# A change to a kernel

A Trainium2 kernel in Tile. Each change is traced through the code before it is run; then its result is given, and at the end why.

## The inputs

From the reference program:

~~~python
D_MODEL = 1024
BATCH = 1
SEQ = 512
DEPTH = 2
N_MIXERS = 2
EPS = 1e-6
LRU_WIDTH = 1280
LRU_BLOCKS = 10
LRU_BLOCK_W = LRU_WIDTH // LRU_BLOCKS
LRU_CONV = 4
LRU_C = 8.0
N_HEADS = 16
HEAD_DIM = 64
N_KV = 4
GROUP = N_HEADS // N_KV
N_BRANCH = 3
CMP_BLOCK = 32
CMP_STRIDE = 16
CMP_HIDDEN = 256
SEL_BLOCK = 64
N_SELECT = 8
WINDOW = 512
Q_BLOCK = 64
FORCED_BONUS = 1e4
NEG = -1e30
Q_COLS = N_HEADS * HEAD_DIM
KV_COLS = 2 * N_KV * HEAD_DIM
NSA_IN = Q_COLS + N_BRANCH * KV_COLS + N_BRANCH * N_HEADS
D_FF = 3072
FFN_CONV = 3
kernel_name = "hybrid_rglru_nsa_convffn"
_drawn_inputs = setup_inputs
def setup_inputs(seed: int = 0) -> dict:
    key = jax.random.key(seed)
    ks = iter(jax.random.split(key, 32))
    n_a = len(range(0, DEPTH, N_MIXERS))
    n_b = len(range(1, DEPTH, N_MIXERS))
    def nrm(shape, scale):
        return jax.random.normal(next(ks), shape, jnp.float32) * scale
    def gain(shape):
        return 1.0 + nrm(shape, 0.05)
    x = nrm((BATCH, SEQ, D_MODEL), 1.0)
    lru_norm_g = gain((n_a, D_MODEL))
    lru_w_in = nrm((n_a, D_MODEL, 2 * LRU_WIDTH), D_MODEL ** -0.5)
    lru_conv_w = nrm((n_a, LRU_CONV, LRU_WIDTH), LRU_CONV ** -0.5)
    lru_conv_b = nrm((n_a, LRU_WIDTH), 0.02)
    lru_gate_w = nrm((n_a, 2, LRU_BLOCKS, LRU_BLOCK_W, LRU_BLOCK_W), LRU_BLOCK_W ** -0.5)
    lru_gate_b = nrm((n_a, 2, LRU_WIDTH), 0.1)
    a_c = jax.random.uniform(next(ks), (n_a, LRU_WIDTH), jnp.float32, 0.9, 0.999)
    s = a_c ** (1.0 / LRU_C)
    lru_a_param = jnp.log(s) - jnp.log1p(-s)
    lru_w_out = nrm((n_a, LRU_WIDTH, D_MODEL), LRU_WIDTH ** -0.5)
    nsa_norm_g = gain((n_b, D_MODEL))
    nsa_w_in = nrm((n_b, D_MODEL, NSA_IN), D_MODEL ** -0.5)
    nsa_cmp_pos = nrm((n_b, 2, CMP_BLOCK, HEAD_DIM), 0.1)
    nsa_cmp_w1 = nrm((n_b, 2, CMP_BLOCK * HEAD_DIM, CMP_HIDDEN), (CMP_BLOCK * HEAD_DIM) ** -0.5)
    nsa_cmp_b1 = nrm((n_b, 2, CMP_HIDDEN), 0.02)
    nsa_cmp_w2 = nrm((n_b, 2, CMP_HIDDEN, HEAD_DIM), CMP_HIDDEN ** -0.5)
    nsa_w_out = nrm((n_b, Q_COLS, D_MODEL), Q_COLS ** -0.5)
    ffn_norm_g = gain((DEPTH, D_MODEL))
    ffn_w_in = nrm((DEPTH, D_MODEL, 2 * D_FF), D_MODEL ** -0.5)
    ffn_conv_w = nrm((DEPTH, FFN_CONV, D_FF), FFN_CONV ** -0.5)
    ffn_conv_b = nrm((DEPTH, D_FF), 0.02)
    ffn_w_out = nrm((DEPTH, D_FF, D_MODEL), D_FF ** -0.5)
    final_norm_g = gain((D_MODEL,))
    return {"x": x, "lru_norm_g": lru_norm_g, "lru_w_in": lru_w_in, "lru_conv_w": lru_conv_w,
            "lru_conv_b": lru_conv_b, "lru_gate_w": lru_gate_w, "lru_gate_b": lru_gate_b,
            "lru_a_param": lru_a_param, "lru_w_out": lru_w_out, "nsa_norm_g": nsa_norm_g,
            "nsa_w_in": nsa_w_in, "nsa_cmp_pos": nsa_cmp_pos, "nsa_cmp_w1": nsa_cmp_w1,
            "nsa_cmp_b1": nsa_cmp_b1, "nsa_cmp_w2": nsa_cmp_w2, "nsa_w_out": nsa_w_out,
            "ffn_norm_g": ffn_norm_g, "ffn_w_in": ffn_w_in, "ffn_conv_w": ffn_conv_w,
            "ffn_conv_b": ffn_conv_b, "ffn_w_out": ffn_w_out, "final_norm_g": final_norm_g}
def setup_inputs(seed=0):
    import zlib
    import numpy as np
    out = dict(_drawn_inputs(seed))
    spreads = {}
    factors = {'lru_gate_b': 3.014, 'nsa_norm_g': 2.73, 'nsa_cmp_b1': 8.0, 'ffn_conv_b': 3.863}
    for name, (base, spread) in spreads.items():
        noise = np.random.default_rng([zlib.crc32(name.encode()), seed]).standard_normal(out[name].shape)
        drawn = base * np.exp(spread * noise) if base else spread * noise
        out[name] = __import__('jax').numpy.asarray(drawn.astype(out[name].dtype))
    for name, factor in factors.items():
        out[name] = (out[name] * factor).astype(out[name].dtype)
    return out
~~~

## The kernel

This version passes the check below. Parts that the changes do not touch are left out, as marked.

~~~python
from contextlib import ExitStack
import numpy as np
import concourse.bass as bass
import concourse.bacc as bacc
import concourse.tile as tile
from concourse import mybir
from concourse.bass_utils import run_bass_kernel_spmd
F32 = mybir.dt.float32
F32R = mybir.dt.float32r
AF = mybir.ActivationFunctionType
ALU = mybir.AluOpType
AX = mybir.AxisListType
NEG = -1e30
NT = 512
KD = 8
# ... lines 16 to 22 stand in the diff
SLOPE = [2.0 ** (-0.5 * (h + 1)) for h in range(16)]
P_LRUG, P_NSAG, P_FFNG, P_FING = 0, 8, 16, 32
P_CW, P_CB, P_GB, P_AP = 40, 80, 90, 110
# ... lines 26 to 33 stand in the diff
    c[:, C_ID:C_ID + 128] = np.eye(128)
    d = np.arange(512)[None] - 384 - p
    c[:, C_D:C_D + 512] = np.where(d <= 0, d, NEG)
    for i in range(4):
        t = 128 * i + p
        j = np.arange(32)[None]
        dd = np.where((16 * j + 31 <= t) & (j < 31), 16 * j + 15.5 - t, NEG)
        c[:, C_DC + 32 * i:C_DC + 32 * i + 32] = dd
    for m in range(8):
        c[:64, C_SC + m] = 0.125 / SLOPE[2 * m]
# ... lines 44 to 49 stand in the diff
        self.ctx, self.tc, self.a, self.stages = ctx, tc, a, stages
        self.nc = tc.nc
        nc = self.nc
        self.T, self.V, self.S, self.G = nc.tensor, nc.vector, nc.scalar, nc.gpsimd
        ep = lambda **k: ctx.enter_context(tc.tile_pool(**k))
# ... lines 55 to 61 stand in the diff
            gw = lambda n: (a["lru_gate"][n], 256, True)
            for n in range(NB):
                w.append((a["lru_in"][n], 1024, True))
                w.append((a["lru_in"][NB + n], 1024, True))
                if n > 0:
                    w.append(gw(n - 1))
            oa = [(a["lru_oa"][m], 128 * KA, True) for m in range(KD)]
            ob = [(a["lru_ob"][m], 128 * (NB - KA), True) for m in range(KD)]
            w += [gw(NB - 1)] + oa[:DEF] + ob[:DEF]
            for m in range(DEF, KD):
                w += [oa[m], ob[m]]
        for l in range(2):
            if l == 1 and "nsa" in self.stages:
                w += self.nsa_plan()
            if f"ffn{l}" in self.stages:
                for f in range(NF):
                    w.append((a["ffn_in"][l, f], 1024, True))
                    w.append((a["ffn_in"][l, NF + f], 1024, True))
                for m in range(KD):
                    for c in range(3):
                        w.append((a["ffn_out"][l, m, c], 1024, True))
        self.ws, self.wi, self.wd, self.wsp = w, 0, 0, 0
        self.wraw, self.wt = {}, {}
    def _dma(self, i):
        src, n, sp = self.ws[i]
        raw = self.wp.tile([128, 1024], F32, name="wraw", bufs=2)
        self.nc.sync.dma_start(raw[:, :n], src)
        self.wraw[i] = raw
    def _split(self, i):
        src, n, sp = self.ws[i]
        raw = self.wraw.pop(i)
# ... lines 93 to 95 left out
        hi = self.wp.tile([128, 1024], F32R, name="whi", bufs=3)
        lo = self.wp.tile([128, 1024], F32R, name="wlo", bufs=3)
# ... lines 98 to 100 left out
    def w(self):
        i = self.wi
        self.wi += 1
        while self.wd < min(i + DMA, len(self.ws)):
            self._dma(self.wd)
            self.wd += 1
        while self.wsp < min(i + 1 + SPL, len(self.ws)):
            with self.tc.high_priority(offset=HP):
                self._split(self.wsp)
            self.wsp += 1
        return self.wt.pop(i)
    def mm3(self, ps, wh, wl, xh, xl, first, last):
        mm = self.T.matmul
        mm(ps, wh, xh, start=first, stop=False)
        mm(ps, wh, xl, start=False, stop=False)
        mm(ps, wl, xh, start=False, stop=last)
    def proj(self, ps, w, xs, ks, nk=KD, M=128, off=0):
        hi, lo = w
        for j, k in enumerate(ks):
            xh, xl = xs[k]
            sl = slice(j * M, (j + 1) * M)
            self.mm3(ps, hi[:, sl], lo[:, sl], xh, xl, k == 0, k == nk - 1)
    def tact(self, out, in_, func, **k):
        ins = self.S.activation(out, in_, func, **k)
        ins = getattr(ins, "ins", ins)
        grp = {AF.Tanh: AF.Sigmoid}.get(func, func)
        if grp == self.tgrp:
            deps = self.tins[:1]
        else:
            deps, self.tins, self.tgrp = self.tins, [], grp
        for d in deps:
            self.tc.add_manual_dep(ins, d, mybir.DependencyInfo(
                mybir.DependencyClass.NoSync, mybir.DependencyReason.DATA), reason="table order")
        self.tins.append(ins.name)
    def norm_begin(self, gcol):
        self.gcol = gcol
        self.ssum = self.np_.tile([128, NT], F32, name="ssum", bufs=1)
        self.xs = [None] * KD
# ... lines 139 to 142 left out
    def norm_split(self, k):
        x = self.x[k]
        g = self.prm[:, self.gcol + k:self.gcol + k + 1]
        xh = self.cp.tile([128, NT], F32R, name=f"xh{k}")
        xl = self.cp.tile([128, NT], F32R, name=f"xl{k}")
        self.S.activation(xh, x, AF.Copy, scale=g)
        self.V.scalar_tensor_tensor(xl, x, g, xh.bitcast(F32), op0=ALU.mult, op1=ALU.subtract)
        self.xs[k] = (xh, xl)
    def norm_sq(self, k):
        x = self.x[k]
        if k == 0:
            self.S.activation(self.ssum, x, AF.Square)
        else:
# ... lines 156 to 175 stand in the diff
        self.rbc = self.np_.tile([128, NT], F32, name="rbc", bufs=1)
        self.S.activation(self.rbc, ps, AF.Copy)
    def start(self):
        nc, a = self.nc, self.a
        self.prm = self.cp.tile([128, P_END], F32, name="prm")
        self.cst = self.cp.tile([128, C_END], F32, name="cst")
        self.x = [self.cp.tile([128, NT], F32, name=f"x{k}") for k in range(KD)]
        self.plan()
        self.tins, self.tgrp = [], None
        self.mhalf = self.cp.tile([128, 4], F32, name="mhalf")
        self.V.memset(self.mhalf, -0.5)
        warm = self.cp.tile([128, 4], F32, name="warm")
        self.S.activation(warm, self.mhalf, AF.Copy)
        nc.scalar.dma_start(self.prm, a["prm"])
# ... lines 190 to 194 left out
        nc.scalar.dma_start(self.cst, a["cst"])
        self.ident = self.cst[:, C_ID:C_ID + 128]
# ... lines 197 to 216 left out
                self.ffn(int(s[-1]))
        self.final()
    def resid(self, m, ps, last=True):
        self.V.tensor_add(self.x[m], ps, self.x[m])
        if last:
            if m == 0:
# ... lines 223 to 229 stand in the diff
            if raw:
                self.V.tensor_copy(o, self.x[k])
            else:
                self.V.scalar_tensor_tensor(o, self.x[k], self.prm[:, P_FING + k:P_FING + k + 1],
                                            self.rbc, op0=ALU.mult, op1=ALU.mult)
            (self.nc.scalar if k % 2 else self.nc.sync).dma_start(self.a["out"][k], o)
    def lru(self):
        S, V, G, T, prm = self.S, self.V, self.G, self.T, self.prm
# ... lines 238 to 245 stand in the diff
            def project(d, n):
                d[n] = acc.tile([128, NT], F32, name="acc")
                self.proj(d[n], self.w(), self.xs, range(KD))
            def yev(n):
                y[n] = hp.tile([128, NT], F32R, name=f"hh{n}").bitcast(F32)
                V.tensor_mul(y[n], py[n], self.rbc)
            def conv(n):
                xr = p.tile([128, NT], F32, name="xr")
                V.tensor_mul(xr, px[n], self.rbc)
                xc[n] = p.tile([128, NT], F32, name="xc", bufs=3)
                S.activation(xc[n], xr, AF.Identity, scale=col(P_CW + 30 + n), bias=col(P_CB + n))
                for k in (2, 1, 0):
                    d = 3 - k
                    V.scalar_tensor_tensor(xc[n][:, d:], xr[:, :NT - d], col(P_CW + 10 * k + n),
                                           xc[n][:, d:], op0=ALU.mult, op1=ALU.add)
                ch = p.tile([128, NT], F32R, name="ch")
                cl = p.tile([128, NT], F32R, name="cl")
                S.activation(ch, xc[n], AF.Copy)
                V.tensor_sub(cl, xc[n], ch.bitcast(F32))
                xcs[n] = (ch, cl)
            def gate_mm(n):
                hi, lo = self.w()
                pg[n] = []
                for j in range(2):
                    ps = acc.tile([128, NT], F32, name="pg", bufs=2)
                    sl = slice(128 * j, 128 * j + 128)
# ... lines 272 to 284 left out
            def sqrts(ns):
                for n in ns:
                    sq[n] = p.tile([128, NT], F32, name="sqr", bufs=5)
# ... lines 288 to 315 left out
            def burst(ns):
# ... lines 317 to 319 left out
                for j, n in enumerate(ns):
# ... lines 321 to 324 left out
            for n in range(NB):
                project(py, n)
                if n > 0:
                    conv(n - 1)
                if n > 1:
                    gate_act(n - 2)
                    if n - 2 in last:
                        burst(last[n - 2])
                tick()
                project(px, n)
# ... lines 335 to 341 stand in the diff
            def outp(ps, ks):
                hi, lo = self.w()
                for j, k in enumerate(ks):
                    sl = slice(j * 128, j * 128 + 128)
                    self.mm3(ps, hi[:, sl], lo[:, sl], *hy[k], k == 0, k == NB - 1)
            conv(NB - 1)
# ... lines 348 to 350 left out
            while late:
# ... lines 352 to 355 left out
            while late:
                tick()
            po = {}
            for m in range(DEF):
                po[m] = acc.tile([128, NT], F32, name="acc")
                outp(po[m], range(KA))
            for m in range(DEF):
                outp(po[m], range(KA, NB))
                self.resid(m, po[m])
            for m in range(DEF, KD):
                po[m] = acc.tile([128, NT], F32, name="acc")
# ... lines 367 to 369 left out
    def softplus(self, hp):
        V, S = self.V, self.S
        t = lambda nm: hp.tile([128, NB], F32, name="sp_" + nm)
        z, nz, mx, ab, ex = t("z"), t("nz"), t("mx"), t("ab"), t("ex")
        V.tensor_scalar(z, self.prm[:, P_AP:P_AP + NB], -1.0, None, op0=ALU.mult)
        V.tensor_scalar(mx, z, 0.0, None, op0=ALU.max)
        V.scalar_tensor_tensor(ab, z, -1.0, z, op0=ALU.mult, op1=ALU.max)
        self.tact(ex, ab, AF.Exp, scale=-1.0)
        d, q, q2, po = t("d"), t("q"), t("q2"), t("po")
        V.tensor_scalar(d, ex, 2.0, None, op0=ALU.add)
        V.reciprocal(d, d)
        V.tensor_mul(q, ex, d)
        V.tensor_mul(q2, q, q)
        V.tensor_scalar(po, q2, 2.0 / 17.0, 2.0 / 15.0, op0=ALU.mult, op1=ALU.add)
        for k in (13, 11, 9, 7, 5, 3, 1):
            V.tensor_mul(po, po, q2)
            V.tensor_scalar(po, po, 2.0 / k, None, op0=ALU.add)
        V.tensor_mul(po, po, q)
        V.tensor_add(po, po, mx)
        sp = hp.tile([128, 2, NB], F32, name="sp")
        V.tensor_scalar(sp[:, 0], po, 4.0, None, op0=ALU.mult)
        V.tensor_scalar(sp[:, 1], po, -8.0, None, op0=ALU.mult)
        return sp
    def ffn(self, l):
        S, V, prm = self.S, self.V, self.prm
        col = lambda c: prm[:, c:c + 1]
# ... lines 396 to 408 stand in the diff
                V.tensor_mul(ar, pa, self.rbc)
                t = p.tile([128, NT], F32, name="t")
                c = P_FW + 72 * l + f
                S.activation(t, ar, AF.Identity, scale=col(c + 48), bias=col(P_FB + 24 * l + f))
                for k in (1, 0):
                    d = 2 - k
                    V.scalar_tensor_tensor(t[:, d:], ar[:, :NT - d], col(c + 24 * k), t[:, d:],
                                           op0=ALU.mult, op1=ALU.add)
                self.tact(t, t, AF.Gelu_apprx_tanh)
                b = p.tile([128, NT], F32, name="b")
                V.tensor_mul(b, pb, self.rbc)
# ... lines 420 to 422 left out
                S.activation(hh, b, AF.Copy)
                V.tensor_sub(hl, b, hh.bitcast(F32))
                h.append((hh, hl))
            for m in range(KD):
                ps = acc.tile([128, NT], F32, name="acc")
                for c in range(3):
                    self.proj(ps, self.w(), h, range(8 * c, 8 * c + 8), nk=NF)
# ... lines 430 to 450 stand in the diff
            Kch = kp.tile([128, 4, 32], F32R, name="Kch")
# ... lines 452 to 483 stand in the diff
                self.proj(ps, self.w(), self.xs, range(KD))
                return ps
            def q_tile(m):
                ps = project()
                qn = qp.tile([128, NT], F32, name="qn", bufs=1)
                V.scalar_tensor_tensor(qn, ps, cst[:, C_SC + m:C_SC + m + 1], self.rbc,
                                       op0=ALU.mult, op1=ALU.mult)
                qa = qp.tile([128, NT], F32R, name="qa")
                qb = qp.tile([128, NT], F32R, name="qb")
                S.activation(qa[:64], qn[:64], AF.Copy)
                S.activation(qb[64:], qn[64:], AF.Copy)
                V.tensor_sub(qa[64:], qn[:64], qa[:64].bitcast(F32))
                V.tensor_sub(qb[:64], qn[64:], qb[64:].bitcast(F32))
                Q[2 * m], Q[2 * m + 1] = qa, qb
            def k_tile(br, j):
                ps = project()
                kn = qp.tile([128, NT], F32, name="qn", bufs=1)
                V.tensor_mul(kn, ps, self.rbc)
                for gg in range(2):
                    g = 2 * j + gg
                    src = kn[64 * gg:64 * gg + 64]
                    for o in (gg, 1 - gg):
                        S.activation(K2h[g][64 * o:64 * o + 64, br], src, AF.Copy)
# ... lines 507 to 512 stand in the diff
                xh, xl = self.xs[k]
                sl = slice(48 * k, 48 * k + 48)
                self.mm3(pg[:48], hi[:, sl], lo[:, sl], xh, xl, k == 0, k == 7)
# ... lines 516 to 678 stand in the diff
                oh, ol = oT[g]
                S.activation(oh[:, :, qs], Ou, AF.Copy)
                V.tensor_sub(ol[:, :, qs], Ou, oh[:, :, qs].bitcast(F32))
            def outp(hf, m):
                ps = newacc()
                hi, lo = self.w()
                for j in range(4):
                    sl = slice(128 * j, 128 * j + 128)
                    oh, ol = oT[2 * hf + j // 2]
                    self.mm3(ps, hi[:, sl], lo[:, sl], oh[:, j % 2], ol[:, j % 2], j == 0, j == 3)
                self.resid(m, ps, last=(hf == 1))
            fill = [lambda m=m: q_tile(m) for m in (2, 3)]
# ... lines 691 to 706 stand in the diff
                outp(1, m)
def body(tc, a, stages=("lru", "ffn0", "nsa", "ffn1")):
    with ExitStack() as ctx:
        Trunk(ctx, tc, a, stages).run()
def pack(inputs):
    f = {k: np.asarray(v) for k, v in inputs.items()}
    kt = lambda w, m: w.reshape(-1, 128, m, 128).transpose(2, 1, 0, 3)
    c = np.ascontiguousarray
    col = lambda v: v.reshape(-1, 128).T
    d = {}
    d["x"] = c(f["x"][0].T.reshape(8, 128, 512))
    prm = [col(f["lru_norm_g"][0]), col(f["nsa_norm_g"][0]), col(f["ffn_norm_g"][0]),
           col(f["ffn_norm_g"][1]), col(f["final_norm_g"])]
    prm += [col(f["lru_conv_w"][0, k]) for k in range(4)]
    prm += [col(f["lru_conv_b"][0])]
    prm += [col(f["lru_gate_b"][0, j]) for j in range(2)]
    prm += [col(f["lru_a_param"][0])]
    prm += [col(f["ffn_conv_w"][l, k]) for l in range(2) for k in range(3)]
    prm += [col(f["ffn_conv_b"][l]) for l in range(2)]
    prm += [col(f["nsa_cmp_b1"][0, j]) for j in range(2)]
    for kv in range(2):
        for par in range(2):
# ... lines 729 to 740 left out
    kv = 1024 + 512 * np.arange(3)
# ... lines 742 to 746 left out
    w1 = f["nsa_cmp_w1"][0].reshape(2, 4, 4, 128, 256)
    d["cmp_w1"] = c(w1.transpose(0, 1, 3, 2, 4)).reshape(2, 4, 128, 1024)
    w2 = f["nsa_cmp_w2"][0].reshape(2, 2, 128, 64)
    w2 = np.concatenate([w2, w2], 3)
# ... lines 751 to 767 left out
~~~

## The check

Each version is built for the chip and then run in the instruction-level simulator with its race detector on. The run must end, and the outputs must be finite and agree with the reference within bounds. A version can fail by a data race, a semaphore race, a deadlock, NaN or inf, wrong values, a read of memory that it has not written, or a refusal by the build. The simulator fills memory that was never written with NaN and refuses most reads of bytes that still belong to an earlier tile. Tile gives a tile its slot at its first write; tiles of one tag take their slots in the order in which the code first writes them, while other ready work may be reordered; a deadlock over slots is found when the kernel is built.

## Change 1, to the kernel above

~~~diff
--- before.py
+++ after.py
@@ -16,7 +16,8 @@
 NB = 10
 NF = 24
 SPL, DMA = 2, 4
-NP = 11
+NP = 10
+NO, NTB, LEAD, FR = 1, 3, 1, 0.55
 ORD = (3, 0, 2, 1)
 HP = 100
 KA, DEF = 8, 5
@@ -26,8 +27,8 @@
 P_FW, P_FB = 120, 264
 P_B1, P_POS = 312, 316
 P_END = 380
-C_ID, C_D, C_DC, C_SC, C_ROW, C_ONE = 0, 128, 640, 768, 776, 777
-C_END = 778
+C_ID, C_D, C_DC, C_SC, C_ROW, C_ONE, C_SL = 0, 128, 640, 768, 776, 777, 778
+C_END = 794
 def constants():
     c = np.zeros((128, C_END), np.float32)
     p = np.arange(128)[:, None]
@@ -44,6 +45,7 @@
         c[64:, C_SC + m] = 0.125 / SLOPE[2 * m + 1]
     c[:, C_ROW] = np.arange(128) >= 31
     c[:, C_ONE] = 1.0
+    c[:, C_SL:C_SL + 16] = SLOPE
     return c
 class Trunk:
     def __init__(self, ctx, tc, a, stages):
@@ -55,7 +57,6 @@
         self.cp = ep(name="cp", bufs=1)
         self.wp = ep(name="wp", bufs=3)
         self.np_ = ep(name="np", bufs=2)
-        self.misc = ep(name="misc", bufs=1, space=bass.MemoryType.PSUM)
     def plan(self):
         a, w = self.a, []
         if "lru" in self.stages:
@@ -156,20 +157,20 @@
             sq = self.np_.tile([128, NT], F32, name="sq")
             self.S.activation(sq, x, AF.Square)
             self.V.tensor_add(self.ssum, self.ssum, sq)
-    def norm_finish(self):
+    def norm_finish(self, newps):
         T, V = self.T, self.V
         for k in self.sqpend:
             self.norm_sq(k)
         self.sqpend = []
-        ps = self.misc.tile([128, NT], F32, name="mps")
+        ps = newps()
         for t in range(4):
             T.matmul(ps[:, t:t + 1], self.ssum[:, 128 * t:128 * t + 128],
                      self.cst[:, C_ONE:C_ONE + 1], start=True, stop=True)
-        v = self.np_.tile([128, 4], F32, name="nv")
+        v = self.np_.tile([128, 4], F32, name="nv", bufs=1)
         V.tensor_scalar(v, ps[:, :4], 1.0 / 1024.0, 1e-6, op0=ALU.mult, op1=ALU.add)
-        self.rtok = self.np_.tile([128, 4], F32, name="rtok")
+        self.rtok = self.np_.tile([128, 4], F32, name="rtok", bufs=1)
         self.G.tensor_tensor(self.rtok, v, self.mhalf, op=ALU.pow)
-        ps = self.misc.tile([128, NT], F32, name="mps")
+        ps = newps()
         for t in range(4):
             T.matmul(ps[:, 128 * t:128 * t + 128], self.rtok[:, t:t + 1].to_broadcast([128, 128]),
                      self.ident, start=True, stop=True)
@@ -223,7 +224,8 @@
                 self.norm_begin(self.next_g)
             self.norm_add(m, self.next_split)
     def final(self):
-        self.norm_finish()
+        with self.tc.tile_pool(name="fin_ps", bufs=2, space=bass.MemoryType.PSUM) as fp:
+            self.norm_finish(lambda: fp.tile([128, NT], F32, name="acc"))
         raw = "raw" in self.stages
         for k in range(KD):
             o = self.np_.tile([128, NT], F32, name="sq")
@@ -238,8 +240,9 @@
         with ExitStack() as s:
             hp = s.enter_context(self.tc.tile_pool(name="lru_h", bufs=1))
             p = s.enter_context(self.tc.tile_pool(name="lru_t", bufs=2))
-            acc = s.enter_context(self.tc.tile_pool(name="lru_ps", bufs=5, space=bass.MemoryType.PSUM))
+            acc = s.enter_context(self.tc.tile_pool(name="lru_ps", bufs=6, space=bass.MemoryType.PSUM))
             col = lambda c: prm[:, c:c + 1]
+            newacc = lambda: acc.tile([128, NT], F32, name="acc")
             py, px, pg = {}, {}, {}
             y, xc, xcs, r, ig, u, sq = {}, {}, {}, {}, {}, {}, {}
             hy = {}
@@ -335,7 +338,7 @@
                 if n > 0:
                     gate_mm(n - 1)
                 if n == 0:
-                    self.norm_finish()
+                    self.norm_finish(newacc)
                     self.sp = self.softplus(hp)
                 yev(n)
                 tick()
@@ -396,13 +399,13 @@
         with ExitStack() as s:
             hp = s.enter_context(self.tc.tile_pool(name=f"ffn_h{l}", bufs=1))
             p = s.enter_context(self.tc.tile_pool(name=f"ffn_t{l}", bufs=2))
-            acc = s.enter_context(self.tc.tile_pool(name=f"ffn_ps{l}", bufs=6, space=bass.MemoryType.PSUM))
+            acc = s.enter_context(self.tc.tile_pool(name=f"ffn_ps{l}", bufs=8, space=bass.MemoryType.PSUM))
             h = []
             for f in range(NF):
                 pa = acc.tile([128, NT], F32, name="acc")
                 self.proj(pa, self.w(), self.xs, range(KD))
                 if f == 0:
-                    self.norm_finish()
+                    self.norm_finish(lambda: acc.tile([128, NT], F32, name="acc"))
                 pb = acc.tile([128, NT], F32, name="acc")
                 self.proj(pb, self.w(), self.xs, range(KD))
                 ar = p.tile([128, NT], F32, name="ar")
@@ -430,21 +433,22 @@
                 self.resid(m, ps)
     def nsa_plan(self):
         a = self.a
-        w = [(a["nsa_v"][c], 1024, True) for c in range(4)]
-        w.append((a["nsa_g"], 384, True))
         i = lambda m: (a["nsa_in"][m], 1024, True)
-        w += [i(m) for m in (8, 9, 10, 11, 12, 14, 0, 1)]
-        for kv in range(2):
-            w += [(a["cmp_w1"][kv, c], 1024, False) for c in range(4)]
-        w.append((a["cmp_w2"], 512, False))
+        w = [i(m) for m in (8, 9, 10, 11)]
+        w += [(a["nsa_v"][c], 1024, True) for c in range(4)]
+        w += [(a["nsa_g"], 384, True)]
+        w += [i(m) for m in (12, 14, 0, 1)]
         w += [i(m) for m in (2, 3, 13, 15, 4, 5, 6, 7)]
         w += [(a["nsa_out"][h, m], 512, True) for h in range(2) for m in range(KD)]
         return w
     def nsa(self):
         S, V, G, T, prm, cst = self.S, self.V, self.G, self.T, self.prm, self.cst
-        tc = self.tc
+        tc, a = self.tc, self.a
         with ExitStack() as s:
             kp = s.enter_context(tc.tile_pool(name="nsa_k", bufs=1))
+            qp = s.enter_context(tc.tile_pool(name="nsa_q", bufs=3))
+            accp = s.enter_context(tc.tile_pool(name="nsa_acc", bufs=2, space=bass.MemoryType.PSUM))
+            newacc = lambda: accp.tile([128, NT], F32, name="acc")
             K2h = [kp.tile([128, 2, NT], F32R, name=f"K2h{g}") for g in range(4)]
             K2l = [kp.tile([128, 2, NT], F32R, name=f"K2l{g}") for g in range(4)]
             V2 = kp.tile([128, 4, 2, 4, 128], F32R, name="V2")
@@ -452,32 +456,6 @@
             Kcl = kp.tile([128, 4, 32], F32R, name="Kcl")
             Vc = kp.tile([128, 4, 128], F32R, name="Vc")
             gtok = kp.tile([128, 4, 48], F32, name="gtok")
-            with tc.tile_pool(name="nsa_vps", bufs=1, space=bass.MemoryType.PSUM) as vps:
-                pv = [vps.tile([128, NT], F32, name=f"v{t}") for t in range(4)]
-                for c in range(4):
-                    hi, lo = self.w()
-                    for kk in range(2):
-                        k = 2 * c + kk
-                        xh, xl = self.xs[k]
-                        sl = slice(512 * kk, 512 * kk + 512)
-                        for t in range(4):
-                            ts = slice(128 * t, 128 * t + 128)
-                            T.matmul(pv[t], xh[:, ts], hi[:, sl], start=(k == 0), stop=False)
-                            T.matmul(pv[t], xh[:, ts], lo[:, sl], start=False, stop=False)
-                            T.matmul(pv[t], xl[:, ts], hi[:, sl], start=False, stop=(k == 7))
-                self.norm_finish()
-                for t in range(4):
-                    rt = self.rtok[:, t:t + 1]
-                    pvv = pv[t].rearrange("p (b g d) -> p b g d", b=2, g=4)
-                    hi = V2[:, t, :, :, 0:64]
-                    S.activation(hi, pvv, AF.Copy, scale=rt)
-                    V.scalar_tensor_tensor(V2[:, t, :, :, 64:128], pvv, rt, hi.bitcast(F32),
-                                           op0=ALU.mult, op1=ALU.subtract)
-            ps_ = s.enter_context(tc.tile_pool(name="nsa_ps", bufs=2, space=bass.MemoryType.PSUM))
-            qp = s.enter_context(tc.tile_pool(name="nsa_q", bufs=3))
-            newacc = lambda: ps_.tile([128, NT], F32, name="acc", bufs=2)
-            newT = lambda: ps_.tile([128, NT], F32, name="pT", bufs=2)
-            newS = lambda: ps_.tile([128, NT], F32, name="pS", bufs=2)
             Q = {}
             def project():
                 ps = newacc()
@@ -507,6 +485,48 @@
                     for o in (0, 1):
                         V.tensor_sub(K2l[g][64 * o:64 * o + 64, br], src,
                                      K2h[g][64 * gg:64 * gg + 64, br].bitcast(F32))
+            cs = s.enter_context(ExitStack())
+            cp = cs.enter_context(tc.tile_pool(name="nsa_c", bufs=1))
+            vps = cs.enter_context(tc.tile_pool(name="nsa_vps", bufs=1, space=bass.MemoryType.PSUM))
+            Gt = [cp.tile([128, 16, 4, 31], F32, name=f"G{kv}") for kv in range(2)]
+            for kv in range(2):
+                for j in range(2):
+                    ps = project()
+                    if kv == 0 and j == 0:
+                        self.norm_finish(newacc)
+                    t0 = cp.tile([128, NT], F32, name="t0", bufs=2)
+                    V.tensor_mul(t0, ps, self.rbc)
+                    tv = t0.rearrange("p (c l) -> p l c", l=16)
+                    for gg in range(2):
+                        b = 64 * gg
+                        for par in range(2):
+                            ob = 64 * par
+                            for hf in range(2):
+                                src = tv[b:b + 64, par::2, hf:hf + 31]
+                                pc = P_POS + 32 * kv + 16 * par + 8 * hf
+                                pos = prm[b:b + 64, pc:pc + 8].unsqueeze(2).to_broadcast([64, 8, 31])
+                                eng = V if hf == 0 else G
+                                eng.tensor_add(Gt[kv][ob:ob + 64, 8 * hf:8 * hf + 8, 2 * j + gg, :],
+                                               src, pos)
+            pv = [vps.tile([128, NT], F32, name=f"v{t}") for t in range(4)]
+            for c in range(4):
+                hi, lo = self.w()
+                for kk in range(2):
+                    k = 2 * c + kk
+                    xh, xl = self.xs[k]
+                    sl = slice(512 * kk, 512 * kk + 512)
+                    for t in range(4):
+                        ts = slice(128 * t, 128 * t + 128)
+                        T.matmul(pv[t], xh[:, ts], hi[:, sl], start=(k == 0), stop=False)
+                        T.matmul(pv[t], xh[:, ts], lo[:, sl], start=False, stop=False)
+                        T.matmul(pv[t], xl[:, ts], hi[:, sl], start=False, stop=(k == 7))
+            for t in range(4):
+                rt = self.rtok[:, t:t + 1]
+                pvv = pv[t].rearrange("p (b g d) -> p b g d", b=2, g=4)
+                hi = V2[:, t, :, :, 0:64]
+                S.activation(hi, pvv, AF.Copy, scale=rt)
+                V.scalar_tensor_tensor(V2[:, t, :, :, 64:128], pvv, rt, hi.bitcast(F32),
+                                       op0=ALU.mult, op1=ALU.subtract)
             hi, lo = self.w()
             pg = newacc()
             for k in range(KD):
@@ -516,163 +536,159 @@
             gT = qp.tile([128, NT], F32, name="qn", bufs=1)
             V.tensor_mul(gT[:48], pg[:48], self.rbc[:48])
             self.tact(gT[:48], gT[:48], AF.Sigmoid)
-            pt = newT()
+            pt = newacc()
             for t in range(4):
                 T.transpose(pt[:, 48 * t:48 * t + 48], gT[:48, 128 * t:128 * t + 128], self.ident[:48, :48])
             V.tensor_copy(gtok, pt[:, :192].rearrange("p (t c) -> p t c", t=4))
             V.tensor_scalar(gtok[:, 0, 0:16], gtok[:, 0, 0:16], cst[:, C_ROW:C_ROW + 1], None, op0=ALU.mult)
-            with tc.tile_pool(name="nsa_c", bufs=1) as cp:
-                Gt = [cp.tile([128, 16, 4, 31], F32, name=f"G{kv}") for kv in range(2)]
-                for kv in range(2):
-                    for j in range(2):
-                        ps = project()
-                        t0 = cp.tile([128, NT], F32, name="t0", bufs=2)
-                        V.tensor_mul(t0, ps, self.rbc)
-                        tv = t0.rearrange("p (c l) -> p l c", l=16)
-                        for gg in range(2):
-                            b = 64 * gg
-                            for par in range(2):
-                                ob = 64 * par
-                                for hf in range(2):
-                                    src = tv[b:b + 64, par::2, hf:hf + 31]
-                                    pc = P_POS + 32 * kv + 16 * par + 8 * hf
-                                    pos = prm[b:b + 64, pc:pc + 8].unsqueeze(2).to_broadcast([64, 8, 31])
-                                    eng = V if hf == 0 else G
-                                    eng.tensor_add(Gt[kv][ob:ob + 64, 8 * hf:8 * hf + 8, 2 * j + gg, :],
-                                                   src, pos)
-                for br in range(2):
-                    k_tile(br, 0)
-                q_tile(0)
-                q_tile(1)
-                hid = []
-                for kv in range(2):
-                    pm = [newacc() for _ in range(2)]
-                    for c in range(4):
-                        raw = self.w()
-                        for jj in range(4):
-                            j = 4 * c + jj
-                            for m in range(2):
-                                T.matmul(pm[m][:, :124], raw[:, 256 * jj + 128 * m:256 * jj + 128 * m + 128],
-                                         Gt[kv][:, j].rearrange("p g c -> p (g c)"),
-                                         start=(j == 0), stop=(j == 15))
-                    hd = cp.tile([128, 2, 4, 32], F32, name=f"hid{kv}")
-                    V.memset(hd[:, :, :, 31:32], 0.0)
-                    for m in range(2):
-                        S.activation(hd[:, m, :, :31], pm[m][:, :124].rearrange("p (g c) -> p g c", g=4),
-                                     AF.Gelu_apprx_tanh, bias=prm[:, P_B1 + 2 * kv + m:P_B1 + 2 * kv + m + 1])
-                    hid.append(hd)
-                w2 = self.w()
-                pk = newacc()
+            for br in range(2):
+                k_tile(br, 0)
+            hid = []
+            w1 = []
+            for kv in range(2):
+                pm = [newacc() for _ in range(2)]
+                for c in range(4):
+                    raw = cp.tile([128, 1024], F32, name="w1", bufs=3)
+                    self.nc.sync.dma_start(raw, a["cmp_w1"][kv, c])
+                    for jj in range(4):
+                        j = 4 * c + jj
+                        for m in range(2):
+                            T.matmul(pm[m][:, :124], raw[:, 256 * jj + 128 * m:256 * jj + 128 * m + 128],
+                                     Gt[kv][:, j].rearrange("p g c -> p (g c)"),
+                                     start=(j == 0), stop=(j == 15))
+                hd = cp.tile([128, 2, 4, 32], F32, name=f"hid{kv}")
+                V.memset(hd[:, :, :, 31:32], 0.0)
                 for m in range(2):
-                    T.matmul(pk[:, :128], w2[:, 128 * m:128 * m + 128],
-                             hid[0][:, m].rearrange("p g c -> p (g c)"), start=(m == 0), stop=(m == 1))
-                Kcf = Kch.rearrange("p g c -> p (g c)")
-                S.activation(Kcf, pk[:, :128], AF.Copy)
-                V.tensor_sub(Kcl.rearrange("p g c -> p (g c)"), pk[:, :128], Kcf.bitcast(F32))
-                hv4 = cp.tile([128, 2, 4, 4, 32], F32, name="hv4")
+                    self.tact(hd[:, m, :, :31], pm[m][:, :124].rearrange("p (g c) -> p g c", g=4),
+                              AF.Gelu_apprx_tanh, bias=prm[:, P_B1 + 2 * kv + m:P_B1 + 2 * kv + m + 1])
+                hid.append(hd)
+            w2 = cp.tile([128, 512], F32, name="w2")
+            self.nc.sync.dma_start(w2, a["cmp_w2"])
+            pk = newacc()
+            for m in range(2):
+                T.matmul(pk[:, :128], w2[:, 128 * m:128 * m + 128],
+                         hid[0][:, m].rearrange("p g c -> p (g c)"), start=(m == 0), stop=(m == 1))
+            Kcf = Kch.rearrange("p g c -> p (g c)")
+            S.activation(Kcf, pk[:, :128], AF.Copy)
+            V.tensor_sub(Kcl.rearrange("p g c -> p (g c)"), pk[:, :128], Kcf.bitcast(F32))
+            hv4 = cp.tile([128, 2, 4, 4, 32], F32, name="hv4")
+            for m in range(2):
+                V.tensor_copy(hv4[:, m], hid[1][:, m].unsqueeze(2).to_broadcast([128, 4, 4, 32]))
+            pk = newacc()
+            for g in range(4):
                 for m in range(2):
-                    V.tensor_copy(hv4[:, m], hid[1][:, m].unsqueeze(2).to_broadcast([128, 4, 4, 32]))
-                pk = newacc()
-                for g in range(4):
-                    for m in range(2):
-                        T.matmul(pk[:, 64 * g:64 * g + 64], hv4[:, m, g].rearrange("p r c -> p (r c)"),
-                                 w2[:, 256 + 128 * m:256 + 128 * m + 64], start=(m == 0), stop=(m == 1))
-                pkv = pk[:, :256].rearrange("p (g d) -> p g d", g=4)
-                S.activation(Vc[:, :, :64], pkv, AF.Copy)
-                V.tensor_sub(Vc[:, :, 64:], pkv, Vc[:, :, :64].bitcast(F32))
+                    T.matmul(pk[:, 64 * g:64 * g + 64], hv4[:, m, g].rearrange("p r c -> p (r c)"),
+                             w2[:, 256 + 128 * m:256 + 128 * m + 64], start=(m == 0), stop=(m == 1))
+            pkv = pk[:, :256].rearrange("p (g d) -> p g d", g=4)
+            S.activation(Vc[:, :, :64], pkv, AF.Copy)
+            V.tensor_sub(Vc[:, :, 64:], pkv, Vc[:, :, :64].bitcast(F32))
+            q_tile(0)
+            q_tile(1)
+            cs.close()
             ap_ = s.enter_context(tc.tile_pool(name="nsa_a", bufs=2))
-            Pbd = []
-            for b in range(1):
-                pair = []
-                for nm in ("h", "l"):
-                    t = ap_.tile([128, 4, 128], F32R, name=f"pbd{nm}{b}", bufs=1)
-                    G.memset(t.bitcast(F32), 0.0)
-                    pair.append(t)
-                Pbd.append(pair)
+            ps_ = s.enter_context(tc.tile_pool(name="nsa_ps", bufs=1, space=bass.MemoryType.PSUM))
+            newT = lambda: ps_.tile([128, NT], F32, name="pT", bufs=NTB)
+            newS = lambda: ps_.tile([128, NT], F32, name="pS", bufs=2)
+            newP = lambda dt: ap_.tile([128, NT], dt, name="P", bufs=NP)
             oT = {}
-            def scores(g, i):
+            Vz = ap_.tile([128, 4, 128], F32R, name="Vz", bufs=1)
+            G.memset(Vz.bitcast(F32), 0.0)
+            def compressed(g):
+                pc = newT()
+                for i in range(4):
+                    for r in range(4):
+                        lq = Q[4 * g + r][:, 128 * i:128 * i + 128]
+                        co = pc[:, 128 * i + 32 * r:128 * i + 32 * r + 32]
+                        T.matmul(co, lq, Kch[:, g], start=True, stop=False)
+                        T.matmul(co, lq, Kcl[:, g], start=False, stop=True)
+                X = ap_.tile([128, NT], F32, name="X", bufs=1)
+                v4 = lambda t: t.rearrange("p (i r c) -> p i r c", i=4, r=4)
+                v3 = lambda t: t.rearrange("p (h c) -> p h c", c=32)
+                dt = cst[:, C_DC:C_DC + 128].rearrange("p (i c) -> p i c", c=32)
+                V.tensor_add(v4(X), v4(pc), dt.unsqueeze(2).to_broadcast([128, 4, 4, 32]))
+                mx = ap_.tile([128, 16], F32, name="mx", bufs=1)
+                V.reduce_max(mx, v3(X), axis=AX.X)
+                V.tensor_sub(v3(X), v3(X), mx.unsqueeze(2).to_broadcast([128, 16, 32]))
+                for i in range(4):
+                    sl = cst[:, C_SL + 4 * g:C_SL + 4 * g + 4].unsqueeze(2).to_broadcast([128, 4, 32])
+                    G.tensor_mul(v4(X)[:, i], v4(X)[:, i], sl)
+                self.tact(X, X, AF.Exp)
+                sm = ap_.tile([128, 4, 4], F32, name="smc", bufs=1)
+                V.reduce_sum(sm.rearrange("p i r -> p (i r)"), v3(X), axis=AX.X)
+                V.reciprocal(sm, sm)
+                V.tensor_mul(sm, sm, gtok[:, :, 4 * g:4 * g + 4])
+                G.tensor_mul(v3(X), v3(X), sm.rearrange("p i r -> p (i r)").unsqueeze(2).to_broadcast([128, 16, 32]))
+                pt = newT()
+                for i in range(4):
+                    ts = slice(128 * i, 128 * i + 128)
+                    T.transpose(pt[:, ts], X[:, ts], self.ident)
+                ph = ap_.tile([128, NT], F32R, name="ch", bufs=1)
+                pl = ap_.tile([128, NT], F32R, name="cl", bufs=1)
+                S.activation(ph, pt, AF.Copy)
+                V.tensor_sub(pl, pt, ph.bitcast(F32))
+                return ph, pl
+            def scores(g, i, br):
                 n = 128 * (i + 1)
-                sm = ap_.tile([128, 3, 4], F32, name="sm")
-                nm = ap_.tile([128, 3, 4], F32, name="nm")
-                P = {}
+                sm = ap_.tile([128, 4], F32, name="sm")
+                nm = ap_.tile([128, 4], F32, name="nm")
+                P = []
                 qs = slice(128 * i, 128 * i + 128)
+                per = 4 // (i + 1)
                 for r in range(4):
                     h = 4 * g + r
                     lq = Q[h][:, qs]
-                    sl = SLOPE[h]
-                    sp = None
-                    for br in range(2):
-                        if i >= 2 or br == 0:
-                            sp = newS()
-                        o = 256 * br if i < 2 else 0
-                        so = sp[:, o:o + n]
-                        T.matmul(so, lq, K2h[g][:, br, :n], start=True, stop=False)
-                        T.matmul(so, lq, K2l[g][:, br, :n], start=False, stop=True)
-                        if i >= 2 or br == 0:
-                            pt = ap_.tile([128, NT], F32, name="P", bufs=NP)
-                        pp = pt[:, o:o + n]
-                        V.tensor_tensor_reduce(pp, so, cst[:, C_D + 384 - 128 * i:C_D + 512],
-                                               -sl, 3e38, ALU.add, ALU.min,
-                                               accum_out=nm[:, br + 1, r:r + 1])
-                        self.tact(pp, pp, AF.Exp, scale=-1.0, bias=nm[:, br + 1, r:r + 1],
-                                  accum_out=sm[:, br + 1, r:r + 1])
-                        P[r, br] = pp
-                pc = newS()
-                Pc = ap_.tile([128, 4, 32], F32, name="Pc")
+                    if r % per == 0:
+                        sp, pt = newS(), newP(F32)
+                    o = n * (r % per)
+                    so, pp = sp[:, o:o + n], pt[:, o:o + n]
+                    T.matmul(so, lq, K2h[g][:, br, :n], start=True, stop=False)
+                    T.matmul(so, lq, K2l[g][:, br, :n], start=False, stop=True)
+                    V.tensor_tensor_reduce(pp, so, cst[:, C_D + 384 - 128 * i:C_D + 512],
+                                           -SLOPE[h], 3e38, ALU.add, ALU.min,
+                                           accum_out=nm[:, r:r + 1])
+                    self.tact(pp, pp, AF.Exp, scale=-1.0, bias=nm[:, r:r + 1],
+                              accum_out=sm[:, r:r + 1])
+                    P.append(pp)
+                c = ap_.tile([128, 4], F32, name="c")
+                V.reciprocal(c, sm)
+                gc = 16 * (br + 1) + 4 * g
+                V.tensor_mul(c, c, gtok[:, i, gc:gc + 4])
                 for r in range(4):
-                    lq = Q[4 * g + r][:, qs]
-                    co = pc[:, 32 * r:32 * r + 32]
-                    T.matmul(co, lq, Kch[:, g], start=True, stop=False)
-                    T.matmul(co, lq, Kcl[:, g], start=False, stop=True)
-                for r in range(4):
-                    V.tensor_tensor_reduce(Pc[:, r], pc[:, 32 * r:32 * r + 32],
-                                           cst[:, C_DC + 32 * i:C_DC + 32 * i + 32],
-                                           -SLOPE[4 * g + r], 3e38, ALU.add, ALU.min,
-                                           accum_out=nm[:, 0, r:r + 1])
-                    self.tact(Pc[:, r], Pc[:, r], AF.Exp, scale=-1.0, bias=nm[:, 0, r:r + 1],
-                              accum_out=sm[:, 0, r:r + 1])
-                c = ap_.tile([128, 3, 4], F32, name="c")
-                V.reciprocal(c, sm)
-                V.tensor_mul(c, c, gtok[:, i].rearrange("p (b g r) -> p b g r", b=3, g=4)[:, :, g])
-                for br in range(2):
+                    G.tensor_scalar(P[r], P[r], c[:, r:r + 1], 1.0, op0=ALU.mult, op1=ALU.mult)
+                return P
+            def values(g, i, br, P):
+                qs = slice(128 * i, 128 * i + 128)
+                if br == 0:
+                    self.po = ps_.tile([128, NT], F32, name="pO", bufs=NO)
+                    if i == ORD[0]:
+                        for r in range(4):
+                            q = slice(32 * r, 32 * r + 32)
+                            V.tensor_copy(Vz[q, r], Vc[q, g].bitcast(F32))
+                po = self.po
+                for kt in range(i + 1):
+                    pt = newT()
                     for r in range(4):
-                        G.tensor_scalar(P[r, br], P[r, br], c[:, br + 1, r:r + 1], 1.0,
-                                        op0=ALU.mult, op1=ALU.mult)
-                V.tensor_mul(Pc, Pc, c[:, 0].unsqueeze(2).to_broadcast([128, 4, 32]))
-                return P, Pc
-            def values(g, i, P, Pc):
-                qs = slice(128 * i, 128 * i + 128)
-                po = ps_.tile([128, NT], F32, name="pO", bufs=1)
-                first = True
-                for br in range(2):
-                    for kt in range(i + 1):
-                        pt = newT()
+                        T.transpose(pt[:, 128 * r:128 * r + 128], P[r][:, 128 * kt:128 * kt + 128], self.ident)
+                    ph = self.np_.tile([128, NT], F32R, name="sq")
+                    pl = ap_.tile([128, NT], F32R, name="pl")
+                    S.activation(ph, pt, AF.Copy)
+                    V.tensor_sub(pl, pt, ph.bitcast(F32))
+                    T.matmul(po, V2[:, kt, br, g], ph, start=(br == 0 and kt == 0), stop=False)
+                    if br == 1 and kt == i:
                         for r in range(4):
-                            T.transpose(pt[:, 128 * r:128 * r + 128], P[r, br][:, 128 * kt:128 * kt + 128],
-                                        self.ident)
-                        ph = self.np_.tile([128, NT], F32R, name="sq")
-                        pl = ap_.tile([128, NT], F32R, name="pl")
-                        S.activation(ph, pt, AF.Copy)
-                        V.tensor_sub(pl, pt, ph.bitcast(F32))
-                        T.matmul(po, V2[:, kt, br, g], ph, start=first, stop=False)
-                        T.matmul(po, V2[:, kt, br, g], pl, start=False, stop=False)
-                        first = False
-                pt = newT()
-                T.transpose(pt[:, :128], Pc.rearrange("p r c -> p (r c)"), self.ident)
-                bh, bl = Pbd[0]
-                for r in range(4):
-                    q = slice(32 * r, 32 * r + 32)
-                    S.activation(bh[q, r], pt[q, :128], AF.Copy)
-                    V.tensor_sub(bl[q, r], pt[q, :128], bh[q, r].bitcast(F32))
-                T.matmul(po, Vc[:, g], bh.rearrange("p r q -> p (r q)"), start=False, stop=False)
-                T.matmul(po, Vc[:, g], bl.rearrange("p r q -> p (r q)"), start=False, stop=True)
+                            for pc in Pc[g]:
+                                T.matmul(po[:, 128 * r:128 * r + 128], Vz[:, r], pc[:, qs],
+                                         start=False, stop=False)
+                    T.matmul(po, V2[:, kt, br, g], pl, start=False, stop=(br == 1 and kt == i))
+                if br == 0:
+                    return
                 tmp = self.np_.tile([128, 4, 128], F32, name="ssum", bufs=1)
                 pov = po.rearrange("p (r q) -> p r q", r=4)
                 S.activation(tmp[:64], pov[64:], AF.Copy)
                 Ou = ap_.tile([128, 2, 128], F32, name="Ou", bufs=1)
                 for e in range(2):
                     V.tensor_add(Ou[64 * e:64 * e + 64], pov[:64, e::2], tmp[:64, e::2])
-                if i == ORD[0]:
+                if g not in oT:
                     pl_, hn, ln = (ap_, f"oh{g}", f"ol{g}") if g < 2 else (kp, f"K2h{g - 2}", f"K2l{g - 2}")
                     oT[g] = (pl_.tile([128, 2, NT], F32R, name=hn, bufs=1),
                              pl_.tile([128, 2, NT], F32R, name=ln, bufs=1))
@@ -691,16 +707,19 @@
             fill += [lambda br=br: k_tile(br, 1) for br in range(2)]
             fill += [lambda m=m: q_tile(m) for m in (4, 5, 6, 7)]
             fill += [lambda m=m: outp(0, m) for m in range(KD)]
-            units = [(g, i) for g in range(4) for i in ORD]
-            pend = None
-            for j, (g, i) in enumerate(units):
-                cur = (g, i, *scores(g, i))
-                if pend:
-                    values(*pend)
-                    if j > 0 and fill:
+            units = [(g, i, br) for g in range(4) for i in ORD for br in range(2)]
+            Pc, Ps = {}, []
+            nf = len(fill)
+            for j in range(len(units) + LEAD):
+                if j < len(units):
+                    g, i, br = units[j]
+                    Ps.append(scores(*units[j]))
+                    if i == ORD[0] and br == 1:
+                        Pc[g] = compressed(g)
+                if j >= LEAD:
+                    values(*units[j - LEAD], Ps[j - LEAD])
+                    while fill and (nf - len(fill)) < (j - LEAD + 1) * FR and (len(fill) > 8 or j - LEAD >= 15):
                         fill.pop(0)()
-                pend = cur
-            values(*pend)
             while fill:
                 fill.pop(0)()
             for m in range(KD):
~~~

### Trace

1. The diff, hunk by hunk.
- Constants: `NP` 11 to 10; `NO, NTB, LEAD, FR = 1, 3, 1, 0.55`; `C_SL` = 778, `C_END` = 794, slopes in 16 new columns.
- `__init__`: PSUM pool `misc` removed.
- `norm_finish(newps)`: both PSUM tiles come from the caller; `nv` and `rtok` get `bufs=1`.
- `final`: pool `fin_ps`, 2 banks. `lru_ps` 5 to 6, `ffn_ps` 6 to 8.
- `nsa_plan`: weight order changed; `cmp_w1`, `cmp_w2` leave the stream.
- `nsa`: `nsa_q`, `nsa_acc` (2 banks) open first; `Gt` block and V projection move under `cs`; `w1`, `w2` get their own DMAs; `cs.close()`; `nsa_ps` with `pT` 3, `pS` 2, `pO` 1.
- New `Vz` and `compressed(g)`; `scores` and `values` work per branch; `if g not in oT`.
- Unit loop: 32 units, fill rule with `FR`.

2. PSUM banks. The Trainium skill, PSUM — Partial Sum Buffer, gives 8 banks of 512 fp32. lru: 6 + `pg` 2 = 8. ffn: 8. nsa before the close: 2 + 4 (`v0..v3`) = 6; after it: 2 + 3 + 2 + 1 = 8. final: 2. All fit.

3. Slots of `acc` in the nsa norm, `bufs=2`. First writes in code order: A (`project()`, kv=0, j=0), B (column sums), C (broadcast). A is read by `V.tensor_mul(t0, ps, self.rbc)`, and `rbc` is copied from C. Does C wait for A? A holds one slot. B takes the other and is read only by `V.tensor_scalar(v, ps[:, :4], ...)`, which needs neither A nor `rbc`. B is released, C takes the free slot, `rbc` is written, A is read. The next `project()` comes after C in tag order and receives a freed slot. With slots drawn from a free pool there is no cycle. lru holds py0, px0, B, C = 4 of 6; ffn holds pa, B, C, pb = 4 of 8.

4. `nv`. The line `v = self.np_.tile([128, 4], F32, name="nv")` is replaced by the `bufs=1` form. A new `rtok` waits for the readers of the old one: the broadcast matmuls and the `V2` scaling, all within the same stage. Closed.

5. Weight order. Plan: 8, 9, 10, 11; `nsa_v` ×4; `nsa_g`; 12, 14; 0, 1; 2, 3; 13, 15; 4 to 7; `nsa_out` ×16. Use: four `Gt` projections, four V chunks, gate, `k_tile(br, 0)` ×2, `q_tile(0)`, `q_tile(1)`, then the fills in list order. They match entry for entry. `w1` (3 slots, 8 tiles) is read only by its matmuls; `pm` takes both `acc` slots after the `k_tile` reads, which do not depend on `w1`.

6. Fill timing. With u = j − 1, pops continue while popped < 0.55(u+1). Totals: u=0: 1; u=1: 2; u=3: 3; u=5: 4; u=7: 5; u=9: 6; u=10: 7; u=12: 8.
- g=1 starts at j=8 and needs Q4..Q7 (pops 1, 2) and `K2h[1]` (early). Present.
- g=2 starts at j=16 and needs pops 3 to 6. g=3 needs pops 7, 8. Present by j=13.
- `outp(0, m)` waits for u ≥ 15, which follows `values(1, 1, 1)`, the last writer of `oT[1]`.

7. Slots of `qa`, `qb`, 3 each. Tiles 0, 1, 2 fill them by j=1. Tile 3 (popped at j=2) needs tile 0 released; its last readers are `scores(0, 1, 1)` at j=7. Is there a cycle? `q_tile(3)` holds `qn` (1 slot) and blocks later fills only. Scores and values of g=0 use `pS`, `P`, `pT`, `pO`, `sq`, none tied to `qn` or `acc`, and ready work may be reordered. Tile 5 waits for tile 2, whose g=1 readers need tile 3 only, which precedes it. No cycle. Tiles 6, 7 wait for tiles 3, 4; g=2 needs tiles 4, 5 and the k tiles, all earlier. The chain resolves.

8. Score packing. `per = 4 // (i + 1)`: i=0: 4, offsets 0..384, n=128; i=1: 2, offsets 0, 256, n=256; i=2: 1, n=384; i=3: 1. All end at or below 512. Each group closes before the next `start=True` in the bank, and bits, not data, are cleared. `P` tiles per unit in order i = 3, 3, 0, 0, 2, 2, 1, 1: 4, 4, 1, 1, 4, 4, 2, 2; two adjacent units hold at most 8 of 10. Gate column `16*(br+1) + 4*g` equals the old `(b g r)` index.

9. `compressed`. `pc` column 128i + 32r + c is written by 16 closed groups, all 512 columns. `dt` is `C_DC` as (i, c). The value is exp(slope·(X − max)), the same as the old exp(−(−sl·X) + min). Masked entries: −1e30·slope gives exp 0. Fully masked rows (t < 31): X rounds to −1e30 throughout, the difference is 0, the sum 32, and `C_ROW` zeroes `gtok[:, 0, 0:16]`. Finite. `gtok[:, :, 4g:4g+4]` is (i, r), branch 0. Both `G.tensor_mul` calls touch SBUF only, start at partition 0, and broadcast on a free dim. The `sm` rearrange is on a contiguous tile.

10. `Vz`. The memset zeroes it through an F32 view, as the removed `pbd` tiles were zeroed; the blocks `Vz[q, r]` start at partitions 0, 32, 64, 96 for input and output alike. The copy reads `Vc` as F32 and writes F32R; the halves were already stored as F32R by their producers, so the value is kept. Row (r', c) of `Vz[:, r]` is nonzero only for r' = r, so the product with `pc[:, qs]` selects head r. Output rows 0..63 carry hi, 64..127 lo, as before. The refill for g+1 is issued in `values(g+1, 3, 0)`, after `values(g, 1, 1)` in code; Tile's tracking of the tile orders the write after those reads.

11. `po` accumulation. The first matmul (br=0, kt=0, `start=True`) writes all 128 × 512, so every bit is set; the eight `Vz` matmuls on 128-column pieces add. `stop` sits on the last full matmul. For i=0, br=1, kt=0: `start` false, `Vz` terms, stop. `self.po` survives from br=0 to br=1, since the two calls are adjacent.

12. `Pc[g]` and its slots. `Pc[0]` is set at j=1, first read at j=2. `compressed(1)` is issued at j=9; the last reader of `Pc[0]` is `values` of unit 7 at j=8. `ch`, `cl` with one slot are released in order. `pT` order: values tiles of unit 7, then `pc`, `pt`; the holder of `pt` waits only on earlier tiles.

13. `oT`. First created at i=3, br=1. For g=2 it takes tag `K2h0`, whose readers ended with g=0. Sound.

14. SBUF. Beside `nsa_c`: new `w1` 12 KiB and `w2` 2 KiB, pool total 15.5 + 4 + 12 + 2 + 2 + 4 = 39.5 KiB. `nsa_a` old: P 22, pbd 4, Pc 1, pl 4, Ou 1, oh/ol 16 = 48 KiB. New: P 20, Vz 2, X 2, ch/cl 4, pl 4, Ou 1, oh/ol 16 = 49 KiB, with smaller `sm`, `nm`, `c`, `nv`, `rtok`. Growth is under 1 KiB, and `nsa_c` stays below the old `nsa_a`. The full total cannot be formed from the printed lines.

15. Table order. `tact` now chains Sigmoid, Gelu, Exp in code order; the Exp group depends on its first member only, so no later fill is tied into a cycle.

16. Weighing. No certain fault appears. Possible ones: the build refusing for SBUF, the peak having grown slightly, and a slot deadlock at step 3 if slots rotated strictly. The riskiest new access is the broadcast tile C, freed for by the read `V.tensor_scalar(v, ps[:, :4], ...)`. The version is expected to pass.

Verdict before the run: it passes the check (chance of passing: 66 in 100).

### Result

The version passed the check.

## Why change 1 passed

A near version failed with a data race:

~~~text
PsumBankConflict: PSUM bank conflict (core 0): PE WRITE(pO_5207) and the earlier PE WRITE(pO_5207) both use PSUM bank 7, partitions 0-31, and nothing orders them: the earlier instruction is PE instruction #3076 and engine PE is only synchronized with PE instructions through #3069. PSUM collision: two Tensor Engine matmuls from different row tiles (stationary operands at SBUF partitions 0 and 32, tiling mode 32x128) write the same PSUM bank quadrant (partitions 0-127 and 0-127) without ordering. The PE array runs different row tiles of one tiling mode concurrently; on trn2 this is NRT error 1004 (PSUM_COLLISION) at 4 or more fp32 columns per matmul and silently wrong sums at 1-2 columns.
[cut]
~~~

From that version to this one (the hunks that bear on the fault; 5 others are left out):

~~~diff
--- before.py
+++ after.py
@@ -587,8 +588,10 @@
             ap_ = s.enter_context(tc.tile_pool(name="nsa_a", bufs=2))
             ps_ = s.enter_context(tc.tile_pool(name="nsa_ps", bufs=1, space=bass.MemoryType.PSUM))
-            newT = lambda: ps_.tile([128, NT], F32, name="pT", bufs=3)
+            newT = lambda: ps_.tile([128, NT], F32, name="pT", bufs=NTB)
             newS = lambda: ps_.tile([128, NT], F32, name="pS", bufs=2)
             newP = lambda dt: ap_.tile([128, NT], dt, name="P", bufs=NP)
             oT = {}
+            Vz = ap_.tile([128, 4, 128], F32R, name="Vz", bufs=1)
+            G.memset(Vz.bitcast(F32), 0.0)
             def compressed(g):
                 pc = newT()
@@ -625,58 +628,59 @@
                 V.tensor_sub(pl, pt, ph.bitcast(F32))
                 return ph, pl
-            def scores(g, i):
+            def scores(g, i, br):
                 n = 128 * (i + 1)
-                sm = ap_.tile([128, 2, 4], F32, name="sm")
-                nm = ap_.tile([128, 2, 4], F32, name="nm")
-                P = {}
+                sm = ap_.tile([128, 4], F32, name="sm")
+                nm = ap_.tile([128, 4], F32, name="nm")
+                P = []
                 qs = slice(128 * i, 128 * i + 128)
+                per = 4 // (i + 1)
                 for r in range(4):
                     h = 4 * g + r
                     lq = Q[h][:, qs]
-                    for br in range(2):
-                        o = 0
-                        if i >= 2 or br == 0:
-                            sp = newS()
-                            pt = newP(F32)
-                        else:
-                            o = 256
-                        so, pp = sp[:, o:o + n], pt[:, o:o + n]
-                        T.matmul(so, lq, K2h[g][:, br, :n], start=True, stop=False)
-                        T.matmul(so, lq, K2l[g][:, br, :n], start=False, stop=True)
-                        V.tensor_tensor_reduce(pp, so, cst[:, C_D + 384 - 128 * i:C_D + 512],
-                                               -SLOPE[h], 3e38, ALU.add, ALU.min,
-                                               accum_out=nm[:, br, r:r + 1])
-                        self.tact(pp, pp, AF.Exp, scale=-1.0, bias=nm[:, br, r:r + 1],
-                                  accum_out=sm[:, br, r:r + 1])
-                        P[r, br] = pp
-                c = ap_.tile([128, 2, 4], F32, name="c")
+                    if r % per == 0:
+                        sp, pt = newS(), newP(F32)
+                    o = n * (r % per)
+                    so, pp = sp[:, o:o + n], pt[:, o:o + n]
+                    T.matmul(so, lq, K2h[g][:, br, :n], start=True, stop=False)
+                    T.matmul(so, lq, K2l[g][:, br, :n], start=False, stop=True)
+                    V.tensor_tensor_reduce(pp, so, cst[:, C_D + 384 - 128 * i:C_D + 512],
+                                           -SLOPE[h], 3e38, ALU.add, ALU.min,
+                                           accum_out=nm[:, r:r + 1])
+                    self.tact(pp, pp, AF.Exp, scale=-1.0, bias=nm[:, r:r + 1],
+                              accum_out=sm[:, r:r + 1])
+                    P.append(pp)
+                c = ap_.tile([128, 4], F32, name="c")
                 V.reciprocal(c, sm)
-                V.tensor_mul(c, c, gtok[:, i].rearrange("p (b g r) -> p b g r", b=3, g=4)[:, 1:, g])
-                for br in range(2):
-                    for r in range(4):
-                        G.tensor_scalar(P[r, br], P[r, br], c[:, br, r:r + 1], 1.0,
-                                        op0=ALU.mult, op1=ALU.mult)
+                gc = 16 * (br + 1) + 4 * g
+                V.tensor_mul(c, c, gtok[:, i, gc:gc + 4])
+                for r in range(4):
+                    G.tensor_scalar(P[r], P[r], c[:, r:r + 1], 1.0, op0=ALU.mult, op1=ALU.mult)
                 return P
-            def values(g, i, P, Pc):
+            def values(g, i, br, P):
                 qs = slice(128 * i, 128 * i + 128)
-                po = ps_.tile([128, NT], F32, name="pO", bufs=1)
-                prs = [(br, kt) for br in range(2) for kt in range(i + 1)]
-                for j, (br, kt) in enumerate(prs):
+                if br == 0:
+                    self.po = ps_.tile([128, NT], F32, name="pO", bufs=NO)
+                    if i == ORD[0]:
+                        for r in range(4):
+                            q = slice(32 * r, 32 * r + 32)
+                            V.tensor_copy(Vz[q, r], Vc[q, g].bitcast(F32))
+                po = self.po
+                for kt in range(i + 1):
                     pt = newT()
                     for r in range(4):
-                        T.transpose(pt[:, 128 * r:128 * r + 128], P[r, br][:, 128 * kt:128 * kt + 128],
-                                    self.ident)
+                        T.transpose(pt[:, 128 * r:128 * r + 128], P[r][:, 128 * kt:128 * kt + 128], self.ident)
                     ph = self.np_.tile([128, NT], F32R, name="sq")
                     pl = ap_.tile([128, NT], F32R, name="pl")
                     S.activation(ph, pt, AF.Copy)
                     V.tensor_sub(pl, pt, ph.bitcast(F32))
-                    T.matmul(po, V2[:, kt, br, g], ph, start=(j == 0), stop=False)
-                    if j == len(prs) - 1:
+                    T.matmul(po, V2[:, kt, br, g], ph, start=(br == 0 and kt == 0), stop=False)
+                    if br == 1 and kt == i:
                         for r in range(4):
-                            q = slice(32 * r, 32 * r + 32)
-                            for pc in Pc:
-                                T.matmul(po[:, 128 * r:128 * r + 128], Vc[q, g], pc[q, qs],
-                                         start=False, stop=False, tile_position=(32 * r, 0))
-                    T.matmul(po, V2[:, kt, br, g], pl, start=False, stop=(j == len(prs) - 1))
+                            for pc in Pc[g]:
+                                T.matmul(po[:, 128 * r:128 * r + 128], Vz[:, r], pc[:, qs],
+                                         start=False, stop=False)
+                    T.matmul(po, V2[:, kt, br, g], pl, start=False, stop=(br == 1 and kt == i))
+                if br == 0:
+                    return
                 tmp = self.np_.tile([128, 4, 128], F32, name="ssum", bufs=1)
                 pov = po.rearrange("p (r q) -> p r q", r=4)
~~~

The weakest place is the compressed-branch term added into `po`, where each head r contracts only 32 rows. The near version wrote it as `T.matmul(po[:, 128 * r:128 * r + 128], Vc[q, g], pc[q, qs], ..., tile_position=(32 * r, 0))`: four row tiles into one `pO` bank. The message names two PE writes to `pO_5207` in bank 7 with stationary operands at partitions 0 and 32, which fits r = 0 and r = 1. The rule comes from the message and from the Trainium skill, PSUM — Partial Sum Buffer: matmuls of different row tiles of one tiling mode must not write one bank quadrant unordered, even at disjoint columns; at 128 columns each, the page gives error 1004.

The passing version issues `T.matmul(po[:, 128 * r:128 * r + 128], Vz[:, r], pc[:, qs], ...)` with both operands on all 128 partitions, so no row tiling arises and the writes land in issue order. Head selection moves into the data: `G.memset(Vz.bitcast(F32), 0.0)` zeroes `Vz`, and `V.tensor_copy(Vz[q, r], Vc[q, g].bitcast(F32))` fills only rows 32r to 32r+31 of block r. All 128 rows of `ph` and `pl` are written from the four transposes, so the zero rows multiply finite values. The chip: not run.

The trace in hindsight. Steps 10 and 11 decided it: `Vz[:, r]` selects head r, and the eight matmuls add onto bits set by the first. The trace never asked about row tiles, and step 16 ranked tile C as riskiest instead. Step 4 holds: the diff replaces the `nv` line with its `bufs=1` form, as step 1 says. Step 8's "All end at or below 512" holds. The result settles the SBUF doubt of step 14 and the slot-rotation doubt of steps 3 and 16. Step 14 could not form the total; `Vc`'s repeated rows in step 10 were taken unchecked.

To carry over. When several short-contraction matmuls add into one PSUM bank, check the start partition of each stationary operand: different 32-row tiles of one tiling mode that write one bank quadrant unordered collide there even at disjoint columns, while zero-padded operands on all 128 partitions do not.
